# A change to a kernel

A Trainium2 kernel in Tile. Each change is traced through the code before it is run; then its result is given, and at the end why.

## The inputs

From the reference program:

~~~python
D_MODEL = 2048
BATCH = 1
SEQ = 512
DEPTH = 1
DEC_BATCH = 8
DEC_SEQ = 8
PAST_LEN = 512
PAGE_SIZE = 128
RET_HEADS = 4
RET_DK = 256
RET_DV = 256
RET_WIDTH = RET_HEADS * RET_DV
RET_CHUNK = 128
NSA_HEADS = 16
NSA_KV = 4
NSA_REP = NSA_HEADS // NSA_KV
HEAD_DIM = 64
NSA_WIDTH = NSA_HEADS * HEAD_DIM
CMP_LEN = 32
CMP_STRIDE = 16
CMP_HIDDEN = 256
SEL_BLK = 64
SEL_TOPK = 16
WINDOW = 512
WIN_QBLK = 128
SEL_QBLK = 32
SCALE = HEAD_DIM ** -0.5
D_MIX = RET_WIDTH + NSA_WIDTH
SPLITS = (RET_HEADS * RET_DK, RET_HEADS * RET_DK, RET_WIDTH, RET_WIDTH, NSA_WIDTH, 6 * NSA_KV * HEAD_DIM, 3 * NSA_HEADS)
D_IN = sum(SPLITS)
D_FF = 5632
CONV_W = 3
EPS = 1e-6
kernel_name = 'retnet_nsa_hymba_convffn_step'
_drawn_inputs = setup_inputs
def setup_inputs(seed: int = 0) -> dict:
    key = jax.random.key(seed)
    ks = iter(jax.random.split(key, 32))
    def nrm(shape, scale):
        return jax.random.normal(next(ks), shape, jnp.float32) * scale
    n_pages = PAST_LEN // PAGE_SIZE
    n_used = DEC_BATCH * n_pages
    n_pool = n_used + max(1, n_used // 4)
    win_buf = min(WINDOW, PAST_LEN)
    L = DEPTH
    return {
        'x_prompt': nrm((BATCH, SEQ, D_MODEL), 1.0),
        'x_sample': nrm((DEC_BATCH, DEC_SEQ, D_MODEL), 1.0),
        'cache_kv': nrm((L, n_pool, PAGE_SIZE, 4, NSA_KV, HEAD_DIM), 1.0),
        'cache_win': nrm((L, DEC_BATCH, win_buf, 2, NSA_KV, HEAD_DIM), 1.0),
        'state_ret': nrm((L, DEC_BATCH, RET_HEADS, RET_DK, RET_DV), 0.5),
        'state_conv': nrm((L, DEC_BATCH, CONV_W - 1, 2 * D_FF), 1.0),
        'page_table': jax.random.permutation(next(ks), n_pool)[:n_used].reshape(DEC_BATCH, n_pages).astype(jnp.int32),
        'g_attn': 1.0 + nrm((L, D_MODEL), 0.1),
        'w_in': nrm((L, D_MODEL, D_IN), D_MODEL ** -0.5),
        'q_norm': 1.0 + nrm((L, HEAD_DIM), 0.1),
        'k_norm_cmp': 1.0 + nrm((L, HEAD_DIM), 0.1),
        'k_norm_slc': 1.0 + nrm((L, HEAD_DIM), 0.1),
        'k_norm_win': 1.0 + nrm((L, HEAD_DIM), 0.1),
        'cmp_pe': nrm((L, 2, CMP_LEN, HEAD_DIM), 0.5),
        'cmp_w1': nrm((L, 2, CMP_LEN, HEAD_DIM, CMP_HIDDEN), (CMP_LEN * HEAD_DIM) ** -0.5),
        'cmp_b1': nrm((L, 2, CMP_HIDDEN), 0.01),
        'cmp_w2': nrm((L, 2, CMP_HIDDEN, HEAD_DIM), CMP_HIDDEN ** -0.5),
        'cmp_b2': nrm((L, 2, HEAD_DIM), 0.01),
        'ret_gn': 1.0 + nrm((L, RET_HEADS, RET_DV), 0.1),
        'w_out': nrm((L, D_MIX, D_MODEL), D_MIX ** -0.5),
        'g_ffn': 1.0 + nrm((L, D_MODEL), 0.1),
        'w_up': nrm((L, D_MODEL, 2 * D_FF), D_MODEL ** -0.5),
        'conv_w': nrm((L, CONV_W, 2 * D_FF), CONV_W ** -0.5),
        'conv_b': nrm((L, 2 * D_FF), 0.01),
        'w_down': nrm((L, D_FF, D_MODEL), D_FF ** -0.5),
    }
def setup_inputs(seed=0):
    import zlib
    import numpy as np
    out = dict(_drawn_inputs(seed))
    spreads = {}
    factors = {'q_norm': 3.494, 'k_norm_cmp': 8.0, 'cmp_b1': 8.0, 'cmp_b2': 8.0, 'conv_b': 8.0}
    for name, (base, spread) in spreads.items():
        noise = np.random.default_rng([zlib.crc32(name.encode()), seed]).standard_normal(out[name].shape)
        drawn = base * np.exp(spread * noise) if base else spread * noise
        out[name] = __import__('jax').numpy.asarray(drawn.astype(out[name].dtype))
    for name, factor in factors.items():
        out[name] = (out[name] * factor).astype(out[name].dtype)
    return out
~~~

## The kernel

This version passes the check below. Parts that the changes do not touch are left out, as marked.

~~~python
from collections import deque
from contextlib import ExitStack
import numpy as np
import concourse.bass as bass
from concourse import mybir
from concourse.bass import ds
F32 = mybir.dt.float32
F32R = mybir.dt.float32r
I32 = mybir.dt.int32
AF = mybir.ActivationFunctionType
ALU = mybir.AluOpType
AX = mybir.AxisListType
PSUM = bass.MemoryType.PSUM
DRAM = bass.MemoryType.DRAM
NT = 576
NP = 512
HB = 288
D_FF = 5632
EPS = 1e-6
FW = 594
XB = ((0, 2), (2, 2), (4, 4), (8, 4), (12, 4))
WAIT, NOW, PAUSE = object(), object(), object()
# ... lines 23 to 26 left out
class Stream:
# ... lines 28 to 35 left out
        self.late = None
        self.rest = []
        self.raw_bufs = raw_bufs
        self.ahead = ahead
        self.parts = {}
        self.last_use = {}
    def add(self, key, ap, shape, sub):
        if key not in self.raws:
            self.raws[key] = (ap, shape)
            self.raw_order.append(key)
        self.chunks.append((key, sub))
        self.last_use[key] = len(self.chunks) - 1
        return len(self.chunks) - 1
    def load(self, rows=None):
        key = self.raw_order[self.loaded]
        ap, shape = self.raws[key]
        t = self.k.wpool.tile([128] + list(shape), F32, name="raw", tag="raw", bufs=self.raw_bufs)
        rows = rows or shape[0]
        self.k.nc.sync.dma_start(out=t[:, :rows], in_=ap[:, :rows])
        if rows < shape[0]:
            self.rest.append((t[:, rows:], ap[:, rows:]))
        self.raw_tiles[key] = t
        self.loaded += 1
# ... lines 59 to 61 left out
    def _prep(self):
        key, sub = self.chunks[self.prepped]
        if key not in self.raw_tiles:
            self._lo()
        while key not in self.raw_tiles:
            self.load()
        src = sub(self.raw_tiles[key])
# ... lines 69 to 71 left out
            both = tile("whi", 64 + w)
# ... lines 73 to 75 left out
        else:
            hi, lo = self.parts[self.prepped] = (tile("whi", w), tile("wlo", w))
        self.k.nc.scalar.activation(hi, src, AF.Copy)
        self._lo()
        self.late = (hi, lo, src)
        self.prepped += 1
    def _lo(self):
        if self.late:
            hi, lo, src = self.late
# ... lines 85 to 87 left out
        done = sum(1 for q in self.raw_order[:self.loaded] if self.last_use[q] < self.split)
# ... lines 89 to 96 left out
    def prep_to(self, n):
        while self.prepped < min(len(self.chunks), n):
            self._prep()
        if self.prepped == len(self.chunks):
            self._lo()
# ... lines 102 to 104 left out
        self.written, self.read = {}, {}
        self.last = 0.0
        self.busy = []
    def issue(self, eng, outs, ins, cost, dma=0.0):
# ... lines 109 to 138 left out
class Engine:
    def __init__(self, eng, clock, name, cost):
        self._eng, self._clock, self._name, self._cost = eng, clock, name, cost
    def __getattr__(self, f):
# ... lines 143 to 146 left out
        def call(*a, **kw):
            dma = f == "dma_start"
            c = 0.0 if dma else self._cost(f, a, kw)
            outs = [kw["out"] if "out" in kw else a[0]] + [kw[n] for n in ("accum_out",) if n in kw]
# ... lines 151 to 207 left out
        self.pool, self.clock, self.bufs, self.rings = pool, clock, bufs, {}
    def tile(self, shape, dtype, name, tag=None, bufs=None):
        kw = {} if bufs is None else {"bufs": bufs}
        t = self.pool.tile(shape, dtype, name=name, **({} if tag is None else {"tag": tag}), **kw)
        ring = self.rings.setdefault(tag or name, deque())
        ring.append(t.tensor.name)
        if len(ring) > (bufs or self.bufs):
            old, c = ring.popleft(), self.clock
            c.read[t.tensor.name] = max(c.read.get(old, 0.0), c.written.get(old, 0.0))
        return t
class Thread:
    def __init__(self, gen, time, last):
        self.gen, self.time, self.last, self.eng, self.done = gen, time, last, "pe", False
class Kern:
# ... lines 222 to 224 left out
        self.threads = []
        self.flags = set()
        self.free = {}
        self.slots = {}
        self.held = set()
    def pool(self, es, name, bufs=1, **kw):
        return Pool(es.enter_context(self.tc.tile_pool(name=name, bufs=bufs, **kw)), self.clock, bufs)
    def spawn(self, gen, now=False, first=False):
        k = self.clock
        th = Thread(gen, k.last + 180, k.last)
        self.threads.insert(0, th) if first else self.threads.append(th)
        if now:
            self.step(th)
        return th
    def join(self, *ths):
        while not all(t.done for t in ths):
            yield WAIT
    def step(self, th):
        k = self.clock
        while True:
# ... lines 245 to 253 left out
            now = k.at["pe"]
# ... lines 255 to 280 left out
    def pump(self):
        k = self.clock.at
        for _ in range(6):
            if max(k["dve"], k["act"]) - k["pe"] > self.backlog:
                return
            for th in list(self.threads):
                if self.runs(th) and self.step(th):
                    break
            else:
                return
    backlog = 5000.0
    def until(self, ok):
        idle = 0
        while not ok():
            th = min(self.threads, key=lambda t: t.time)
            self.clock.at["pe"] = max(self.clock.at["pe"], th.time)
            idle = 0 if self.step(th) else idle + 1
            if idle > 2000 * (len(self.threads) + 1):
                raise RuntimeError("threads wait for what never comes")
# ... lines 300 to 308 left out
    def act(self, out, in_, func=AF.Copy, **kw):
        return self.nc.scalar.activation(out, in_, func, **kw)
    def sub(self, out, a, b):
        return self.nc.vector.tensor_tensor(out, a, b, ALU.subtract)
    def split(self, hi, lo, src):
        self.act(hi, src)
        self.sub(lo, src, hi.bitcast(F32))
    def split_ps(self, hi, lo, src, p):
        self.held.add(p.tensor.name)
        return self.spawn(self._split(hi, lo, src, p), first=True)
    def split_sb(self, hi, lo, src):
        return self.spawn(self._split(hi, lo, src), first=True)
    def _split(self, hi, lo, src, p=None):
# ... lines 322 to 327 left out
    def mm(self, out, l, r, start, stop, **kw):
        self.nc.tensor.matmul(out, l, r, start=start, stop=stop, **kw)
# ... lines 330 to 336 left out
    def z(self, name="z"):
        return self.zpool.tile([128, NT], F32, name=name, tag="z")
# ... lines 339 to 371 left out
    def zp(self):
        free = self.slot_free("zp")
        t = self.ps("zp")
        self.clock.read[t.tensor.name] = free
        return t
    @staticmethod
    def halves(ps):
        return ps.rearrange("p (a b) -> p a b", a=2)[:, :, :HB]
    @staticmethod
    def h2(t):
        return t.rearrange("p (a b) -> p a b", a=2)
    def dram(self, name, shape):
        return self.dpool.tile(list(shape), F32, name=name)
    def gemm(self, tiles, on_kt=None, before=None, ahead=None):
        outs = [self.zp() for _ in tiles]
        nq = len(tiles[0][0])
        for q in range(nq):
            parts = [self.st.get(t[0][q]) for t in tiles]
            for i in range(4):
                if before:
                    before(tiles[0][2][4 * q + i])
                for t, o, (hi, lo) in zip(tiles, outs, parts):
                    kt = t[2][4 * q + i]
                    ahi, alo = self.acts[kt] if t[3] is None else t[3][kt]
                    M = t[1]
                    first = q == 0 and i == 0
                    last = q == nq - 1 and i == 3
# ... lines 399 to 414 left out
    def add_tile(self, w, kts, c0, M, key):
        ids = []
        for h in range(len(kts) // 8):
            r = kts[8 * h] * 128
            ap = w[r:r + 1024, c0:c0 + M].rearrange("(k p) c -> p k c", p=128)
            for s in range(2):
                ids.append(self.st.add((key, c0, r), ap, (8, M), lambda t, s=s: t[:, 4 * s:4 * s + 4, :]))
        return ids
# ... lines 423 to 431 left out
    def consts(self, xp):
# ... lines 433 to 439 left out
        load = nc.gpsimd.dma_start
        load(out=rows[0:16], in_=v("g_ffn", 128))
        load(out=rows[16:24], in_=a["ret_gn"].rearrange("l h (r c) -> (l h r) c", c=128))
        load(out=rows[24:28], in_=a["cmp_b1"].rearrange("l c (r p) -> (l c r) p", p=128))
# ... lines 444 to 448 left out
        load(out=rows[34:66], in_=a["cmp_pe"].rearrange("l c (k t) d -> (l c k) (t d)", t=2))
        self.page = cp.tile([1, 32], I32, name="page")
        load(out=self.page, in_=a["page_table"].rearrange("b p -> (b p)").rearrange("(o n) -> o n", o=1))
        self.eps = cp.tile([128, 1], F32, name="eps")
        nc.vector.memset(self.eps, EPS)
        self.half = cp.tile([128, 2], F32, name="half")
# ... lines 455 to 459 left out
        self.vec = cp.tile([128, 82], F32, name="vec")
# ... lines 461 to 470 left out
        self.act(out, in_, AF.Sqrt, scale=1.0 / n, bias=self.eps[:in_.shape[0]])
        self.nc.vector.reciprocal(out, out)
    def x_start(self, xp):
        nc, a = self.nc, self.a
        self.xs, self.xT, self.xblock = [], [], {}
        for b, (k, n) in enumerate(XB):
            c = slice(128 * k, 128 * (k + n))
# ... lines 478 to 483 left out
            if b == 0:
                self.st.load(4)
                self.st.load(4)
# ... lines 487 to 492 left out
    def x_tile(self, kt):
        nc = self.nc
        b, i = self.xblock[kt]
# ... lines 496 to 499 left out
        if i == 0:
            if self.px:
                self.done(self.px)
            self.px = self.ps("fa")
# ... lines 504 to 511 stand in the diff
        self.act(xt[:, NP:], self.px[:, 64 * i:64 * i + 64])
        self.act(hi, xt, scale=g)
        nc.vector.scalar_tensor_tensor(lo, xt, g, hi.bitcast(F32), op0=ALU.mult, op1=ALU.subtract)
        self.acts[kt] = (hi, lo)
        dst = self.dram(f"xT{kt}", (128, NT))
        nc.gpsimd.dma_start(out=dst, in_=xt)
        self.xT.append(dst)
        for _ in range(2):
            if self.sums and kt:
                self.x_sum(*self.sums.pop(0))
    def x_sum(self, b, t):
        x, d = self.xs[b]
        src, o = (x[:, t], self.ss[:, t, b:b + 1]) if t < 4 else (d, self.ssd[:, b:b + 1])
        j = self.junk[t in (1, 4)][:src.shape[0], :src.shape[1]]
        if t in (1, 4):
            self.act(j, src, AF.Square, accum_out=o)
        else:
            self.nc.vector.scalar_tensor_tensor(j, src, 1.0, src, op0=ALU.mult, op1=ALU.mult, accum_out=o)
    def x_norm(self):
        nc = self.nc
        r = self.cpool.tile([128, 5], F32, name="xr")
        nc.vector.tensor_reduce(out=r[:, 0:4], in_=self.ss, axis=AX.X, op=ALU.add)
        nc.vector.tensor_reduce(out=r[:64, 4:5], in_=self.ssd, axis=AX.X, op=ALU.add)
# ... lines 535 to 537 left out
    def x_rstd(self, r):
# ... lines 539 to 541 left out
        self.act(self.rstd[:, :NP], p)
# ... lines 543 to 545 left out
    def ev(self, ps, M=128, scale=None):
# ... lines 547 to 554 left out
    def gates_done(self, ps):
        nc = self.nc
        z, t = self.z(), self.z("zl")
        tt = nc.vector.tensor_tensor
# ... lines 559 to 609 left out
    def norm_heads(self, z, g):
        sq = self.z("sq")
# ... lines 612 to 637 left out
        elif kind in ("k_cmp", "v_cmp"):
# ... lines 639 to 683 left out
        self.spawn(gen, now=True, first=True)
    def compress(self):
        nc, a = self.nc, self.a
        kv = a["cache_kv"][0].rearrange("n (p t) k g d -> n p t k (g d)", t=2)
        with ExitStack() as es:
# ... lines 689 to 711 left out
            order = [(c, s) for c in range(2) for s in range(9)]
# ... lines 713 to 718 left out
                w = [pool.tile([128, 16, 128], F32R, name=f"w1{i}", tag=f"w1{i}{ht}") for i in "hl"]
# ... lines 720 to 735 left out
            for c in range(2):
                for ch in range(3):
# ... lines 738 to 746 left out
                    if ch == 2:
                        while not (f"xc{c}0" in self.flags and f"xc{c}1" in self.flags):
                            yield WAIT
                        xr = [self.z("xr") for _ in range(2)]
# ... lines 751 to 775 left out
                    for ht in range(2):
                        while (c, ht) not in w1:
                            yield WAIT
                        whi, wlo = w1[c, ht]
# ... lines 780 to 802 left out
    def cmp_post(self, c, ch, hid, w2):
# ... lines 804 to 813 left out
        if c == 0:
            sq = self.z("sq")
# ... lines 816 to 886 left out
    def att_group(self, pool, st, g, dc, blk):
        nc = self.nc
        gp, gl = g // 2, g % 2
        hs = slice(64 * gl, 64 * gl + 64)
        def load(kind, n):
            ld = pool.tile([128, 512], F32, name="ld", tag="ld", bufs=3)
            if kind == "v":
                nc.sync.dma_start(out=ld[:, :256].rearrange("p (a b) -> p a b", a=4),
                                  in_=self.vs[n, gp].rearrange("p (a b) -> p a b", a=4)[:, :, hs])
            elif kind == "q":
                for s in range(2):
                    nc.sync.dma_start(out=ld[64 * s:64 * s + 64],
                                      in_=self.qs[2 * g + n // 2][64 * (n % 2):64 * (n % 2) + 64])
            else:
                for s in range(2):
                    nc.sync.dma_start(out=ld[64 * s:64 * s + 64], in_=self.ks[n, gp][hs])
            return ld
# ... lines 904 to 1001 left out
        pl = pool.tile([128, 512], F32R, name="pl", tag="pl", bufs=2)
# ... lines 1003 to 1036 left out
        self.spawn(self.att_values(pool, st, g, r, half, spans, P, m, ths), first=True)
# ... lines 1038 to 1052 left out
        self.act(m, m, scale=-1.0)
# ... lines 1054 to 1095 left out
        vb, ph, pl = st["c", g]
# ... lines 1097 to 1124 left out
            bias = pool.tile([128, 552 + 520], F32, name="bias")
# ... lines 1126 to 1128 left out
            gd = pool.tile([128, 3, 8], F32, name="gd")
# ... lines 1130 to 1147 left out
            def load(b, n, br):
                t = pool.tile([128, 4, 256], F32, name=f"r{n}", tag=f"r{n}", bufs=2)
                if br == 0:
                    for i in range(4):
                        r = nc.sync.value_load(self.page[0:1, 4 * b + i:4 * b + i + 1], min_val=0,
                                               max_val=a["cache_kv"].shape[1] - 1)
                        nc.sync.dma_start(out=t[:, i], in_=kv[ds(r, 1), :, 2 + n].rearrange("o p c -> (o p) c"))
                        yield PAUSE
                else:
                    nc.sync.dma_start(out=t, in_=win[b, :, :, n])
                st["r", n, br, b] = t
# ... lines 1159 to 1176 left out
    def dec_scores(self, pool, st, b, bias, qf, kn, gd, md):
# ... lines 1178 to 1183 left out
        late = []
# ... lines 1185 to 1221 left out
        self.spawn(self.dec_values(pool, st, b, P, m, late, mr, gd, md), first=True)
    def dec_bias(self, P, p, bias, m, br, hf, w):
# ... lines 1224 to 1226 left out
        add = lambda c0, c1, col: self.nc.vector.tensor_tensor_reduce(
# ... lines 1228 to 1233 left out
    def dec_values(self, pool, st, b, P, m, late, mr, gd, md):
# ... lines 1235 to 1237 left out
        mm = pool.tile([128, 3], F32, name="mm", tag="mm", bufs=2)
# ... lines 1239 to 1304 left out
    def ret_done(self, kind, h, half, ps):
# ... lines 1306 to 1311 left out
        if kind in "qk":
# ... lines 1313 to 1318 left out
            tt = nc.vector.tensor_tensor
# ... lines 1320 to 1356 left out
    def ret_head(self, pool, h, zeta, bm, xi, dmk, qx):
# ... lines 1358 to 1472 left out
        sq = [self.z("sq") for _ in range(2)]
# ... lines 1474 to 1513 left out
    def ret_samples(self, pool, h, fx, kd, sd, vd, bm, qx, ths):
# ... lines 1515 to 1562 left out
        nc.vector.tensor_tensor(t, od[0:64], t, ALU.add)
# ... lines 1564 to 1568 left out
        self.act(ss, ss, AF.Sqrt, scale=1.0 / 256, bias=self.eps[:64])
        yield "dve", ss
        nc.vector.reciprocal(ss, ss)
        nc.vector.tensor_scalar(t, t, ss, None, op0=ALU.mult)
# ... lines 1573 to 1581 left out
        yield from self.ret_gate(pool, h, od, NP)
    def ret_state(self, h, b, S, p, load_state):
        sn = self.z("sn")[:, :512]
        yield "dve", p
        self.nc.vector.scalar_tensor_tensor(sn, S[b].rearrange("p a b -> p (a b)"), GAM[h] ** 8, p,
                                            op0=ALU.mult, op1=ALU.add)
        self.done(p)
        self.nc.gpsimd.dma_start(out=self.a["ret_sample"][0, b, h].rearrange("(k p) e -> p k e", p=128),
                                 in_=sn.rearrange("p (k e) -> p k e", k=2))
# ... lines 1591 to 1597 stand in the diff
        queue.dma_start(out=x, in_=self.mix[:, kt])
        yield "act", lo
        self.act(hi, x)
        yield "dve", hi
        self.sub(lo, x, hi.bitcast(F32))
        self.mixs[kt] = (hi, lo)
    def mixed(self, kt):
        self.until(lambda: kt in self.mixs)
    def load_heads(self):
        for h in range(4):
            while not (f"mix{h}0" in self.flags and f"mix{h}{NP}" in self.flags):
                yield WAIT
            for e in range(2):
                self.spawn(self.load_mix(2 * h + e, self.nc.gpsimd), now=True)
            yield NOW
    def xload(self, ot, pool, tags):
        if ot < 16:
            x = pool.tile([128, NT], F32, name="xr", tag=tags[ot % 2])
            self.nc.sync.dma_start(out=x, in_=self.xT[ot])
            return x
    def part_done(self, ot, ps, x):
        h = self.z("hx")
        self.nc.vector.tensor_tensor(self.h2(h), self.halves(ps), self.h2(x), ALU.add)
# ... lines 1621 to 1646 stand in the diff
        pool = self.fpool
        self.cw = pool.tile([128, 4, 88], F32, name="cw")
        for j in range(4):
            t = self.z("cwr")
# ... lines 1651 to 1655 left out
            nc.vector.tensor_copy(self.cw[:, j], p[:, :88])
            yield 0
        self.prev = pool.tile([128, 88, 16], F32, name="prev")
        src = a["state_conv"][0].rearrange("b r (f p) -> f (b r) p", p=128)
        for i in range(11):
            t = self.z("pvr")
            for j in range(8):
                nc.sync.dma_start(out=t[16 * j:16 * j + 16, :128], in_=src[8 * i + j])
            yield t
            p = yield from self.want("fa")
# ... lines 1666 to 1730 stand in the diff
        d = self.dram(f"ct{f}{s}", (126, 128))
        nc.gpsimd.dma_start(out=d, in_=t)
        cols = slice((44 * s + f - n + 1) * 128, (44 * s + f + 1) * 128)
        d = d.rearrange("(k j) p -> k j p", j=7)[:, :n]
# ... lines 1735 to 1758 stand in the diff
        nc.sync.dma_start(out=a["y_sample"].rearrange("b t d -> (b t) d")[:, c], in_=yd)
        yield 0
    def run(self):
        tc, nc, a = self.tc, self.nc, self.a
        with ExitStack() as es:
            pool = lambda n: self.pool(es, n)
            self.dpool = es.enter_context(tc.tile_pool(name="scr", bufs=1, space=DRAM))
# ... lines 1766 to 1773 stand in the diff
            w_in, w_out, w_up, w_down = a["w_in"][0], a["w_out"][0], a["w_up"][0], a["w_down"][0]
            K16 = list(range(16))
            plan = []
            for kind in ("k_cmp", "v_cmp"):
# ... lines 1778 to 1785 left out
            for h in range(4):
                for kind, c0 in (("q", 0), ("k", 1024), ("v", 2048)):
                    for half in range(2):
                        plan.append(("ret", kind, (h, half), c0 + 256 * h + 128 * half))
            rg = [("ret", "g", (h, half), 3072 + 256 * h + 128 * half) for h in range(4) for half in range(2)]
            plan += rg
            pair = list(zip(plan, self.add_pair(w_in, K16, plan[0][3], plan[1][3], "in")))
            turned = K16[8:] + K16[:8]
# ... lines 1794 to 1806 stand in the diff
                self.consts(xp)
                self.x_start(xp)
                self.x_tile(0)
                self.x_tile(1)
                self.st.prep_to(1)
                self.x_tile(2)
                self.st.prep_to(2)
                norm = []
                def before(kt):
                    if kt == 12:
                        norm.append(self.x_norm())
                    if 3 <= kt + 2 < 16:
                        self.x_tile(kt + 2)
                    if kt == 15:
                        self.x_rstd(norm[0])
                    if kt % 4 < 2:
                        self.st.prep_to(2 * (kt // 4) + kt % 4 + 3)
                    elif kt % 4 == 2:
                        self.st._lo()
                first = self.gemm([(ids, 128, K16, None) for p, ids in pair], before=before, ahead=1)
                self.done(self.px)
                self.more_consts()
            mid = es.enter_context(ExitStack())
            self.ppool = self.pool(mid, "nsa", side="right")
# ... lines 1831 to 1842 left out
            self.mix = self.dram("mix", (128, 16, NT))
            for (p, ids), ps in zip(pair, first):
                self.add_post(self.kv_done(p[1], p[2], ps))
            self.spawn(self.background())
            self.mixs = {}
            def take(kt):
                if kt > 7:
                    self.spawn(self.load_mix(kt, nc.sync), now=True, first=True)
            for n, (p, ids) in enumerate(jobs):
                last = n == len(jobs) - 1
                if last:
                    self.until(lambda: "dec" in self.flags)
                    self.spawn(self.load_heads())
                ps, = self.gemm([(ids, 48 if p[0] == "gates" else 128, turned if last else K16, None)],
                                on_kt=take if last else None)
                if p[0] == "kv":
                    self.add_post(self.kv_done(p[1], p[2], ps))
                elif p[0] == "gates":
                    self.add_post(self.gates_done(ps))
                elif p[0] == "q":
# ... lines 1863 to 1865 left out
            x = [self.xload(ot, pp, ("cos", "sin")) for ot in range(2)]
            for ot in range(16):
                ps, = self.gemm([(outs[0][ot], 128, list(range(8, 16)), self.mixs)], before=self.mixed)
                self.part_done(ot, ps, x.pop(0))
# ... lines 1870 to 1934 stand in the diff
            ap = w[512 * c:512 * c + 512, 256 * o2:256 * o2 + 256].rearrange("(k p) c -> p k c", p=128)
            for s in range(2):
                ids.append(self.st.add(("down", c, o2), ap, (4, 256), lambda t, s=s: t[:, :, 128 * s:128 * s + 128]))
        return ids
def constants():
# ... lines 1940 to 1943 left out
    inv = f(1) / np.power(10000.0, ls.astype(np.float64)).astype(f)
    pos = np.concatenate([np.arange(NP), np.tile(NP + np.arange(8), 8)]).astype(f)
    ang = (pos[None] * inv[:, None]).astype(f).astype(np.float64)
# ... lines 1947 to 1976 left out
_INS = ['x_prompt', 'x_sample', 'cache_kv', 'cache_win', 'state_ret', 'state_conv', 'page_table', 'g_attn', 'w_in',
        'q_norm', 'k_norm_cmp', 'k_norm_slc', 'k_norm_win', 'cmp_pe', 'cmp_w1', 'cmp_b1', 'cmp_w2', 'cmp_b2',
        'ret_gn', 'w_out', 'g_ffn', 'w_up', 'conv_w', 'conv_b', 'w_down']
_OUTS = [('y_prompt', (1, 512, 2048)), ('y_sample', (8, 8, 2048)), ('kv_prompt', (1, 1, 512, 4, 4, 64)),
         ('kv_sample', (1, 8, 8, 4, 4, 64)), ('win_prompt', (1, 1, 512, 2, 4, 64)),
         ('win_sample', (1, 8, 512, 2, 4, 64)), ('ret_prompt', (1, 1, 4, 256, 256)),
         ('ret_sample', (1, 8, 4, 256, 256)), ('conv_prompt', (1, 1, 2, 11264)), ('conv_sample', (1, 8, 2, 11264))]
def kernel(**inputs):
# ... lines 1985 to 1991 stand in the diff
        aps[name] = nc.dram_tensor(name, x.shape, mybir.dt.from_np(x.dtype), kind="ExternalInput").ap()
    for name, shape in _OUTS:
        aps[name] = nc.dram_tensor(name, shape, F32, kind="ExternalOutput").ap()
# ... lines 1995 to 1997 left out
    return tuple(r.results[0][name] for name, _ in _OUTS)
~~~

## The check

Each version is built for the chip and then run in the instruction-level simulator with its race detector on. The run must end, and the outputs must be finite and agree with the reference within bounds. A version can fail by a data race, a semaphore race, a deadlock, NaN or inf, wrong values, a read of memory that it has not written, or a refusal by the build. The simulator fills memory that was never written with NaN and refuses most reads of bytes that still belong to an earlier tile. Tile gives a tile its slot at its first write; tiles of one tag take their slots in the order in which the code first writes them, while other ready work may be reordered; a deadlock over slots is found when the kernel is built. The race detector takes semaphore waits and drains, with what follows from them, as order. Queue order serves between TensorE's matmuls and transposes, except in the row-tile case below; on another engine it does not order a compute instruction's write after an earlier compute instruction's read, whatever the distance. It also counts as data races, when nothing orders them, two engines on one PSUM bank and 32-partition quadrant, reads included; two matmuls from different row tiles of one tiling mode into one bank and quadrant; and two Pool instructions in which different Q7 cores both read or both write the same 16 partitions, the cores being counted from each operand's start partition. A wait on an engine's compute instruction covers its earlier compute instructions. Most reads of SBUF or PSUM bytes last written under another tensor's name are refused, padding included.

## Change 1, to the kernel above

~~~diff
--- before.py
+++ after.py
@@ -504,8 +504,7 @@
             self.held.add(self.px.tensor.name)
             for n in range(XB[b][1]):
                 self.tr(self.px[:, 64 * n:64 * n + 64], d[:, 128 * n:128 * n + 128])
-        hi = self.apool.tile([128, NT], F32R, name=f"ah{kt}", tag=f"ah{kt}")
-        lo = self.apool.tile([128, NT], F32R, name=f"al{kt}", tag=f"al{kt}")
+        hi, lo = self.slot(kt)
         xt = self.z("xt")
         g = self.vec[:, kt:kt + 1]
         self.act(xt[:, :NP], p)
@@ -1591,7 +1590,10 @@
         if b + 3 < 8:
             load_state(b + 3)
     def slot(self, k):
-        return [self.apool.tile([128, NT], F32R, name=f"a{n}{k}", tag=f"a{n}{k}") for n in "hl"]
+        pool = self.apool if k < 8 else self.bpool
+        return [pool.tile([128, NT], F32R, name=f"a{n}{k}", tag=f"a{n}{k}") for n in "hl"]
+    def place(self, n, shape=(128, NT), name="pl"):
+        return self.apool.tile(list(shape), F32, name=name, tag=f"a{'hl'[n % 2]}{n // 2}")
     def load_mix(self, kt, queue):
         hi, lo = self.slot(kt)
         x = lo.bitcast(F32)
@@ -1621,26 +1623,42 @@
         self.nc.gpsimd.dma_start(out=self.xT[ot], in_=h)
     def out_done(self, ot, ps, x):
         nc = self.nc
-        h = self.hT[:, ot]
+        i = ot % 8
+        h = x
         nc.vector.tensor_tensor(self.h2(h), self.halves(ps), self.h2(x), ALU.add)
+        nc.gpsimd.dma_start(out=self.xT[ot], in_=h)
+        X = self.z("X")
+        nc.vector.scalar_tensor_tensor(X, h, self.vec[:, 16 + ot:17 + ot], self.rstd, op0=ALU.mult, op1=ALU.mult)
+        lo, hi = X[:, :HB], X[:, HB:]
+        if ot < 8:
+            t = self.z("T12")
+            self.sub(t[:, :HB], hi, lo)
+            self.operand("B11", i, lo)
+            self.operand("T1", i, t[:, :HB])
+            self.halfway = X, t
+        else:
+            X0, t = self.halfway
+            u = self.z("T34")
+            self.sub(t[:, HB:], hi, t[:, :HB])
+            self.operand("T2", i, t[:, HB:])
+            self.sub(u[:, :HB], hi, X0[:, HB:])
+            self.operand("T3", i, u[:, :HB])
+            self.operand("B21", i, lo)
+            self.operand("B22", i, hi)
+            self.sub(u[:, HB:], lo, t[:, HB:])
+            self.operand("T4", i, u[:, HB:])
         sq = self.z("sq")
         self.act(sq, h, AF.Square)
-        if ot == 0:
-            nc.vector.tensor_copy(self.ssq, sq)
-        else:
-            nc.vector.tensor_tensor(self.ssq, self.ssq, sq, ALU.add)
-    def split_h(self, kt, k):
-        hi, lo = self.slot(k)
-        g = self.vec[:, 16 + kt:17 + kt]
-        self.act(hi, self.hT[:, kt], scale=g)
-        self.nc.vector.scalar_tensor_tensor(lo, self.hT[:, kt], g, hi.bitcast(F32), op0=ALU.mult, op1=ALU.subtract)
-        self.acts[kt] = (hi, lo)
-    def second_norm(self):
+        if self.ssq is not None:
+            nc.vector.tensor_tensor(sq, self.ssq, sq, ALU.add)
+        self.ssq = sq
+    def operand(self, name, i, src):
+        hi, lo = self.B[name]
+        self.split(hi[:, i], lo[:, i], src)
+    def second_norm(self, inv):
         def use(i, r):
-            if i:
-                self.nc.vector.tensor_copy(self.rstd[:, NP:NT], r[:, 64:128])
-            else:
-                self.nc.vector.tensor_copy(self.rstd[:, :NP], r)
+            c, r = (slice(NP, NT), r[:, 64:128]) if i else (slice(0, NP), r)
+            self.nc.vector.tensor_tensor(self.rstd[:, c], r, inv[:, c], ALU.mult)
         yield from self.norms([self.ssq], NT, self.ones, 2048, use)
     def ffn_consts(self):
         nc, a = self.nc, self.a
@@ -1666,65 +1684,167 @@
             self.tr(p[:, :128], t[:, :128])
             nc.vector.tensor_copy(self.prev[:, 8 * i:8 * i + 8].rearrange("p a b -> p (a b)"), p[:, :128])
             yield 0
-        self.U = [[pool.tile([128, FW], F32, name=f"u{i}{s}") for s in range(2)] for i in range(2)]
-        for i in range(2):
+    PRODUCTS = (("B11", 0, True), ("T2", 2, True), ("T1", 1, True), ("T3", 2, False),
+                ("B21", 0, False), ("B22", 1, False), ("T4", 2, False))
+    PLACES = {"A21": (0, 10), "A22": (2, 8), "S2": (4,), "A12": (6,)}
+    def weights(self, f, name):
+        m, k = int(name[1]) - 1, int(name[2]) - 1
+        c = D_FF * m + 128 * f
+        src = self.w_up[1024 * k:1024 * k + 1024, c:c + 128].rearrange("(k p) c -> p k c", p=128)
+        if name == "A11":
+            t = self.wpool.tile([128, 8, 128], F32, name="raw", tag="raw", bufs=2)
+            self.nc.sync.dma_start(out=t, in_=src)
+            self.W[f, name] = [t[:, 4 * s:4 * s + 4] for s in range(2)]
+        else:
+            t = self.W[f, name] = self.block(f, name)
             for s in range(2):
-                nc.gpsimd.memset(self.U[i][s][:, 0:2], 0.0)
-        yield 0
-    def conv(self, f, s, ps):
+                self.nc.sync.dma_start(out=t[s], in_=src[:, 4 * s:4 * s + 4])
+    def block(self, f, name):
+        p = self.PLACES[name]
+        return [self.place(p[f % len(p)] + s, (128, 4, 128), name.lower()) for s in range(2)]
+    def wsum(self, f, name):
+        w = self.W
+        out, x, y, op = {"S1": ("A21", "A21", "A22", ALU.add), "S2": (None, "S1", "A11", ALU.subtract),
+                         "S3": ("A11", "A22", "S2", ALU.subtract), "S4": ("S2", "A12", "S2", ALU.subtract)}[name]
+        w[f, name] = w[f, out] if out else self.block(f, name)
+        for o, a, b in zip(w[f, name], w[f, x], w[f, y]):
+            self.nc.vector.tensor_tensor(o, a, b, op)
+    OPERAND = ("A11", "S2", "S1", "S3", "A12", "S4", "A22")
+    def first_parts(self, f, i):
+        self.parts = []
+        for src in self.W[f, self.OPERAND[i]]:
+            hi = self.wpool.tile([128, 4, 128], F32R, name="whi", tag="whi", bufs=4)
+            self.act(hi, src)
+            self.parts.append((hi, src))
+    def second_parts(self):
+        for n, (hi, src) in enumerate(self.parts):
+            lo = self.wpool.tile([128, 4, 128], F32R, name="wlo", tag="wlo", bufs=4)
+            self.sub(lo, src, hi.bitcast(F32))
+            self.parts[n] = hi, lo
+    def product(self, i, parts):
+        name, bank, first = self.PRODUCTS[i]
+        if i == 0:
+            self.Z = [self.zp()]
+        elif i == 1:
+            self.Z.append(self.zp())
+        o = self.Z[bank // 2][:, 512 * (bank % 2):512 * (bank % 2) + HB]
+        bhi, blo = self.B[name]
+        for n, (w, x) in enumerate(((0, bhi), (0, blo), (1, bhi))):
+            for kt in range(8):
+                self.mm(o, parts[kt // 4][w][:, kt % 4], x[:, kt], first and n == 0 and kt == 0,
+                        n == 2 and kt == 7, skip_group_check=True)
+                if kt % 2:
+                    self.pump()
+    def bank(self, b):
+        return self.Z[b // 2][:, 512 * (b % 2):512 * (b % 2) + HB]
+    def u_part(self, s, half, src):
+        tt = self.nc.vector.tensor_tensor
+        U, r = self.U[s], self.rstd
+        if half == 0:
+            tt(U[:, 2:2 + HB], src, r[:, :HB], ALU.mult)
+        else:
+            n = NP - HB
+            tt(U[:, 2 + HB:2 + NP], src[:, :n], r[:, HB:NP], ALU.mult)
+            d = U[:, NP + 2:FW].rearrange("p (b i) -> p b i", i=10)
+            tt(d[:, :, 2:10], src[:, n:].rearrange("p (b t) -> p b t", b=8),
+               r[:, NP:NT].rearrange("p (b t) -> p b t", b=8), ALU.mult)
+    def u_prev(self, f, s):
+        d = self.U[s][:, NP + 2:FW].rearrange("p (b i) -> p b i", i=10)
+        self.nc.gpsimd.tensor_copy(d[:, :, 0:2], self.prev[:, 44 * s + f].rearrange("p (b r) -> p b r", b=8))
+    def evict(self, f, i):
+        tt = self.nc.vector.tensor_tensor
+        if i == 0:
+            z = self.z("su")
+            self.s1, self.u2 = z[:, :HB], z[:, HB:]
+            self.act(self.s1, self.bank(0))
+        elif i == 1:
+            tt(self.u2, self.bank(2), self.s1, ALU.add)
+        elif i == 3:
+            u3 = self.z("u3")[:, :HB]
+            tt(u3, self.bank(2), self.s1, ALU.add)
+            tt(u3, self.bank(1), u3, ALU.add)
+            self.u_part(1, 1, u3)
+            self.u_prev(f, 1)
+        elif i == 4:
+            self.u_part(0, 0, self.bank(0))
+            self.u_prev(f, 0)
+        elif i == 5:
+            tt(self.u2, self.bank(1), self.u2, ALU.add)
+            self.u_part(0, 1, self.u2)
+        elif i == 6:
+            tt(self.s1, self.bank(2), self.s1, ALU.add)
+            self.u_part(1, 0, self.s1)
+    def tap(self, f, s):
+        U, c, w = self.U[s], 44 * s + f, self.cw
+        self.act(self.C[s], U[:, 2:FW], AF.Identity, scale=w[:, 2, c:c + 1], bias=w[:, 3, c:c + 1])
+    def taps(self, f, s):
+        t, U, c, w = self.C[s], self.U[s], 44 * s + f, self.cw
+        for j in range(2):
+            self.nc.vector.scalar_tensor_tensor(t, U[:, j:j + FW - 2], w[:, j, c:c + 1], t, op0=ALU.mult, op1=ALU.add)
+    def gate(self, f):
         nc = self.nc
-        c = 44 * s + f
-        U = self.U[f % 2][s]
-        r = self.rstd
-        tt = nc.vector.tensor_tensor
-        d = U[:, NP + 2:FW].rearrange("p (b i) -> p b i", i=10)
-        tt(U[:, 2:2 + HB], ps[:, :HB], r[:, :HB], ALU.mult)
-        tt(U[:, 2 + HB:2 + NP], ps[:, 512:512 + NP - HB], r[:, HB:NP], ALU.mult)
-        tt(d[:, :, 2:10], ps[:, 512 + NP - HB:512 + HB].rearrange("p (b t) -> p b t", b=8),
-           r[:, NP:NT].rearrange("p (b t) -> p b t", b=8), ALU.mult)
-        nc.gpsimd.tensor_copy(d[:, :, 0:2], self.prev[:, c].rearrange("p (b r) -> p b r", b=8))
+        A, B = self.C
+        g = self.z("g")
+        nc.vector.tensor_tensor(g[:, :NP], A[:, :NP], B[:, :NP], ALU.mult)
+        d = lambda t: bass.AP(tensor=t.tensor, offset=t[:, NP + 2:NP + 3].offset, ap=[t.ap[0], [10, 8], [1, 8]])
+        nc.vector.tensor_tensor(g[:, NP:NT].rearrange("p (b t) -> p b t", b=8), d(A), d(B), ALU.mult)
+        nc.gpsimd.dma_start(out=self.gd[:, f], in_=g)
+    def keep_tail(self, f, s):
+        U = self.U[s]
         if f % 7 == 0:
             self.cst[s] = self.fpool.tile([128, 18, 7], F32, name="cst", tag=f"cst{s}", bufs=1)
         tail = bass.AP(tensor=U.tensor, offset=U[:, NP:NP + 1].offset, ap=[U.ap[0], [10, 9], [1, 2]])
-        nc.gpsimd.tensor_copy(self.cst[s][:, :, f % 7].rearrange("p (k r) -> p k r", r=2), tail)
-        self.convs.add((f, s))
-    def gated(self, f):
-        nc = self.nc
-        w, C = self.cw, []
-        for s in range(2):
-            while (f, s) not in self.convs:
-                yield WAIT
-            U, c = self.U[f % 2][s], 44 * s + f
-            t = self.fpool.tile([128, FW - 2], F32, name="C", tag=f"C{s}", bufs=1)
-            yield "act", U
-            self.act(t, U[:, 2:FW], AF.Identity, scale=w[:, 2, c:c + 1], bias=w[:, 3, c:c + 1])
-            yield "dve", t
-            for j in range(2):
-                nc.vector.scalar_tensor_tensor(t, U[:, j:j + FW - 2], w[:, j, c:c + 1], t, op0=ALU.mult, op1=ALU.add)
-            if s == 0:
-                yield "act", t
-                self.act(t, t, AF.Silu)
-            C.append(t)
-        A, B = C
-        g = self.z("g")
-        yield "dve", A, B
-        nc.vector.tensor_tensor(g[:, :NP], A[:, :NP], B[:, :NP], ALU.mult)
-        d = lambda t: bass.AP(tensor=t.tensor, offset=t[:, NP + 2:NP + 3].offset, ap=[t.ap[0], [10, 8], [1, 8]])
-        nc.vector.tensor_tensor(g[:, NP:NT].rearrange("p (b t) -> p b t", b=8), d(A), d(B), ALU.mult)
-        hi = self.fpool.tile([128, NT], F32R, name="gh", tag="gh", bufs=5)
-        lo = self.fpool.tile([128, NT], F32R, name="gl", tag="gl", bufs=5)
-        yield "act", g
-        self.act(hi, g)
-        yield "dve", hi
-        self.sub(lo, g, hi.bitcast(F32))
-        self.gs[f] = (hi, lo)
+        self.nc.gpsimd.tensor_copy(self.cst[s][:, :, f % 7].rearrange("p (k r) -> p k r", r=2), tail)
+    def convolve(self, f, i):
+        if f < 0:
+            return
+        if i == 0:
+            self.tap(f, 0)
+        elif i == 1:
+            self.tap(f, 1)
+            self.taps(f, 0)
+            for s in range(2):
+                self.keep_tail(f, s)
+            if f % 7 == 6 or f == 43:
+                for s in range(2):
+                    self.spawn(self.tails(f, s))
+        elif i == 2:
+            self.act(self.C[0], self.C[0], AF.Silu)
+        elif i == 3:
+            self.taps(f, 1)
+            self.gate(f)
+    def before_slot(self, f, i):
+        self.evict(*((f, i - 1) if i else (f - 1, 6))) if f or i else None
+        parts = self.parts
+        n = (f, i + 1) if i < 6 else (f + 1, 0)
+        if n[0] < 44:
+            self.first_parts(*n)
+        self.convolve(f - 1, i)
+        if n[0] < 44:
+            self.second_parts()
+        else:
+            self.st.prep_to(2)
+        if i == 0:
+            self.wsum(f, "S3")
+        elif i == 2:
+            self.wsum(f, "S4")
+        elif i == 4 and f < 43:
+            self.wsum(f + 1, "S1")
+        elif i == 5 and f < 43:
+            self.wsum(f + 1, "S2")
+        if f < 43:
+            for name in ((), ("A11",), ("A21", "A22"), (), ("A12",), (), ())[i]:
+                self.weights(f + 1, name)
+        elif i in (1, 4):
+            self.st.load()
+        return parts
     def tails(self, f, s):
         nc, a = self.nc, self.a
         n = f % 7 + 1
         yield self.cst[s]
         p = yield from self.want("fa", hold=True)
         self.tr(p[:126, :128], self.cst[s].rearrange("p k j -> p (k j)"))
-        t = self.fpool.tile([126, 128], F32, name="ct", tag="ct", bufs=2)
+        t = self.z("ct")[:126, :128]
         yield "act", p
         self.act(t, p[:126, :128])
         self.done(p)
@@ -1735,24 +1855,39 @@
         for rows, dst in ((slice(0, 2), a["conv_prompt"][0, 0]),
                           (slice(2, 18), a["conv_sample"][0].rearrange("b r c -> (b r) c"))):
             nc.gpsimd.dma_start(out=dst[:, cols].rearrange("k (j p) -> k j p", p=128), in_=d[rows])
+    def load_gated(self, q):
+        name = ("B11", "T2", "T1", "T3", "B21", "B22", "T4")[q % 7]
+        hi, lo = [self.bpool.tile([128, 4, NT], F32R, name=name + n, tag=name + n) for n in "hl"]
+        x = lo.bitcast(F32)
+        for i in range(4):
+            self.nc.sync.dma_start(out=x[:, i], in_=self.gd[:, 4 * q + i])
+        for i in range(4):
+            yield "act", lo
+            self.act(hi[:, i], x[:, i])
+            yield "dve", hi
+            self.sub(lo[:, i], x[:, i], hi.bitcast(F32)[:, i])
+        for i in range(4):
+            self.gs[4 * q + i] = (hi[:, i], lo[:, i])
+    def load_h(self, ot):
+        t = self.hT[ot] = self.place(ot, name="hT")
+        self.nc.sync.dma_start(out=t, in_=self.xT[ot])
     def down_done(self, ot, ps, last):
-        nc = self.nc
-        h = self.h2(self.hT[:, ot])
-        nc.vector.tensor_tensor(h, self.halves(ps), h, ALU.add)
+        h = self.h2(self.hT[ot])
+        self.nc.vector.tensor_tensor(h, self.halves(ps), h, ALU.add)
         if last:
             self.spawn(self.store_y(ot))
     def store_y(self, ot):
         nc, a = self.nc, self.a
-        h = self.hT[:, ot]
-        yt = self.fpool.tile([128, 4, 128], F32, name="yt", tag="yt", bufs=2)
-        yd = self.fpool.tile([64, 128], F32, name="yd", tag="yd", bufs=2)
+        h = self.hT[ot]
         p = yield from self.want("fa")
         for t in range(4):
             self.tr(p[:, 128 * t:128 * t + 128], h[:, 128 * t:128 * t + 128])
+        yt = self.z("yt")[:, :512].rearrange("p (a b) -> p a b", a=4)
         self.act(yt, p.rearrange("p (a b) -> p a b", a=4))
         yield 0
         p = yield from self.want("fa")
         self.tr(p[:64, :128], h[:, NP:NT])
+        yd = self.z("yd")[:64, :128]
         nc.vector.tensor_copy(yd, p[:64, :128])
         c = slice(128 * ot, 128 * ot + 128)
         nc.sync.dma_start(out=a["y_prompt"][0, :, c].rearrange("(t p) c -> p t c", p=128), in_=yt)
@@ -1766,8 +1901,10 @@
             self.psum = es.enter_context(tc.tile_pool(name="ps", bufs=1, space=PSUM))
             self.cpool = pool("consts")
             self.wpool = pool("w")
+            self.zpool = self.pool(es, "zs", 8)
             self.apool = pool("acts")
-            self.zpool = self.pool(es, "zs", 8)
+            lower = es.enter_context(ExitStack())
+            self.bpool = self.pool(lower, "actsb")
             es.enter_context(tc.manual_schedule())
             self.acts = [None] * 16
             self.st = Stream(self, 2, 4)
@@ -1794,13 +1931,9 @@
             jobs = [(p, self.add_tile(w_in, turned if p is plan[-1] else K16, p[3],
                                       48 if p[0] == "gates" else 128, "in")) for p in plan[2:]]
             outs = [[self.add_tile(w_out, list(range(k, k + 8)), 128 * o, 128, "out") for o in range(16)]
-                    for k in (8, 0)]
-            ups, downs = [], []
-            for f in range(44):
-                ups.append([self.add_tile(w_up, K16, c, 128, "up") for c in (128 * f, D_FF + 128 * f)])
-                if f % 4 == 0 and f:
-                    downs.append(self.add_down(w_down, f // 4 - 1))
-            downs.append(self.add_down(w_down, 10))
+                    for k in (8,)]
+            late = {o: self.add_tile(w_out, K16[:8], 128 * o, 128, "out") for i in range(8) for o in (i, i + 8)}
+            self.w_up = w_up
             self.rstd = self.cpool.tile([128, NT], F32, name="rstd")
             with ExitStack() as xs:
                 xp = self.pool(xs, "xp", side="right")
@@ -1870,65 +2003,96 @@
                 x.append(self.xload(ot + 2, pp, ("cos", "sin")))
             self.drain()
             mid.close()
-            self.finish(es, outs[1], ups, downs)
+            lower.close()
+            self.finish(es, late, w_down)
     def background(self):
         yield from self.compress()
         yield from self.attend()
         yield from self.decode()
         yield from self.retention()
-    def finish(self, es, outs, ups, downs):
+    def finish(self, es, outs, w_down):
         nc, a = self.nc, self.a
         self.fpool = self.pool(es, "ffn", side="right")
-        self.hT = self.fpool.tile([128, 16, NT], F32, name="hT")
-        self.ssq = self.fpool.tile([128, NT], F32, name="ssq", tag="C0", bufs=1)
+        self.bpool = self.pool(es, "big", side="right")
         self.spawn(self.ffn_consts())
-        self.cst = [None, None]
-        x = [self.xload(ot, self.fpool, ("x0", "C1")) for ot in range(2)]
-        K16 = list(range(16))
-        for ot in range(16):
-            free = (lambda kt: kt < 7 and self.split_h(kt + 8, kt)) if ot == 15 else None
-            ps, = self.gemm([(outs[ot], 128, K16[:8], self.mixs)], on_kt=free, before=self.mixed)
-            self.out_done(ot, ps, x.pop(0))
-            x.append(self.xload(ot + 2, self.fpool, ("x0", "C1")))
-            if ot < 8:
-                self.split_h(ot, ot + 8)
-        self.split_h(15, 7)
-        norm = self.spawn(self.second_norm(), first=True)
-        self.gs, self.convs = {}, set()
+        self.cst, self.ssq, self.W = [None, None], None, {}
+        self.B = {name: [self.bpool.tile([128, 8, HB], F32R, name=name + n, tag=name + n) for n in "hl"]
+                  for name, _, _ in self.PRODUCTS}
+        order = [o for i in range(8) for o in (i, i + 8)]
+        def xload(n):
+            if n < 16:
+                x = self.z("xr")
+                nc.sync.dma_start(out=x, in_=self.xT[order[n]])
+                return x
+        def free(kt):
+            if kt == 0:
+                self.weights(0, "A11")
+                self.weights(0, "A21")
+            elif kt == 1:
+                self.weights(0, "A22")
+            elif kt == 3:
+                self.weights(0, "A12")
+            elif kt == 6:
+                self.U = [self.place(12 + s, (128, FW), "u") for s in range(2)]
+                for U in self.U:
+                    nc.gpsimd.memset(U[:, 0:2], 0.0)
+            elif kt == 7:
+                self.C = [self.place(14 + s, (128, FW - 2), "C") for s in range(2)]
+                self.first_parts(0, 0)
+                self.second_parts()
+                self.wsum(0, "S1")
+                self.wsum(0, "S2")
+        x = xload(0)
+        for n, ot in enumerate(order):
+            last = n == 15
+            ps, = self.gemm([(outs[ot], 128, list(range(8)), self.mixs)], on_kt=free if last else None,
+                            before=self.mixed)
+            nx = xload(n + 1)
+            self.out_done(ot, ps, x)
+            x = nx
+        inv = self.z("inv")
+        nc.vector.reciprocal(inv, self.rstd)
+        norm = self.spawn(self.second_norm(inv), first=True)
+        self.gs, self.hT = {}, {}
+        self.gd = self.dram("gd", (128, 44, NT))
+        self.st = Stream(self, 2, 4)
+        downs = [[self.add_tile(w_down, list(range(8 * c, 8 * c + 8)), 128 * ot, 128, "down") for ot in range(16)]
+                 for c in range(5)]
+        downs.append([[j] for j in self.add_down(w_down, 10)])
         win = a["win_sample"].rearrange("l b t k g d -> (l b) t (k g d)")
-        rest = None
         for f in range(44):
-            for s in range(2):
-                ps, = self.gemm([(ups[f][s], 128, K16, None)])
-                if f == 0 and s == 0:
+            for i in range(7):
+                if f == 0 and i == 4:
                     self.until(lambda: norm.done and not self.threads)
-                self.conv(f, s, ps)
-                if s == 0:
-                    self.until(lambda: rest is None or rest.done)
-                    rest = self.spawn(self.gated(f), first=True)
-            if f % 7 == 6:
-                for s in range(2):
-                    self.spawn(self.tails(f, s))
+                parts = self.before_slot(f, i)
+                self.product(i, parts)
+                if f == 43 and i in (0, 1):
+                    self.spawn(self.load_gated(i), now=True)
             if 2 <= f < 18:
                 b, t = (f - 2) // 2, 252 * (f % 2)
                 nc.gpsimd.dma_start(out=win[b, t:t + 252],
                                     in_=a["cache_win"][0, b, 8 + t:260 + t].rearrange("t k g d -> t (k g d)"))
-            if f % 4 == 0 and f:
-                self.down(f // 4 - 1, downs)
-        self.until(lambda: rest.done)
-        for s in range(2):
-            self.spawn(self.tails(43, s))
-        self.down(10, downs)
+        self.evict(43, 6)
+        for i in range(4):
+            self.convolve(43, i)
+        self.down(downs)
         self.drain()
-    def down(self, c, downs):
-        acts = [self.gs[4 * c + i] for i in range(4)]
-        first = [[0, 1]] if c == 10 else [[0], [1]]
-        for ots in first + [[ot] for ot in range(2, 16)]:
-            tiles = self.gemm([([downs[c][ot]], 128, [0, 1, 2, 3], acts) for ot in ots])
-            for ot, ps in zip(ots, tiles):
-                self.down_done(ot, ps, c == 10)
-        for i in range(4):
-            self.gs.pop(4 * c + i)
+    def down(self, downs):
+        nq = 2
+        for ot in range(2):
+            self.load_h(ot)
+        for c in range(6):
+            kts = list(range(8 * c, min(8 * c + 8, 44)))
+            self.until(lambda: kts[-1] in self.gs)
+            for ots in ([[0, 1]] if c == 5 else [[0], [1]]) + [[ot] for ot in range(2, 16)]:
+                tiles = self.gemm([(downs[c][ot], 128, kts, self.gs) for ot in ots])
+                for ot, ps in zip(ots, tiles):
+                    self.down_done(ot, ps, c == 5)
+                    if c == 0 and ot + 2 < 16:
+                        self.load_h(ot + 2)
+                if ots[-1] in (3, 7) and nq < 11:
+                    self.spawn(self.load_gated(nq), now=True)
+                    nq += 1
     def add_down(self, w, c):
         ids = []
         for o2 in range(8):
@@ -1985,7 +2149,7 @@
     import concourse.bacc as _bacc
     import concourse.tile as _tile
     from concourse.bass_utils import run_bass_kernel_spmd as _run
-    nc = _bacc.Bacc("TRN2", target_bir_lowering=False, num_devices=1)
+    nc = _bacc.Bacc("TRN2", target_bir_lowering=False, num_devices=1, dynamic_dma_scratch_size=8192)
     arrays, aps = {}, {}
     for name, x in [(n, np.ascontiguousarray(inputs[n])) for n in _INS] + list(constants().items()):
         arrays[name] = x
~~~

### Trace

1. Hunks in order.
 - `x_tile`: tiles come from `slot(kt)`.
 - `slot`: k<8 uses `apool`, otherwise `bpool`. New `place` puts F32 tiles on tags `ah0..al7`.
 - `out_done`: h stays in x and goes to `xT[ot]`. X, T1..T4 and B operands are made, and `ssq` becomes a chain of z tiles.
 - `second_norm(inv)`: rescales `rstd`.
 - `conv`/`gated` give way to a seven-product scheme on PSUM banks 0, 1, 2 of two `zp` tiles, with single U and C.
 - `tails`, `store_y`: staging moves to z tiles.
 - `load_gated`, `load_h`, `down`: gated values return from DRAM `gd`.
 - `run`: pool order, `lower`, `late`. `finish` is rewritten.
 - `Bacc`: scratch 8192.

2. Is the seven-product algebra right? X rows 0..7 give B11=lo, B12=hi; rows 8..15 give B21, B22. T1=B12-B11, T2=B22-T1, T3=B22-B12. `self.sub(u[:, HB:], lo, t[:, HB:])` gives B21-T2, the negated T4. Weights: S1=A21+A22, S2=S1-A11, S3=A22-S2=A11-A21, S4=A12-S2. Bank 0 holds P(A11,B11), later plus P(A12,B21): C11. Bank 2 holds P(S2,T2)+P(S3,T3), then plus A22 times the negated T4. Bank 1 holds P(S1,T1), then plus P(S4,B22). `evict` 3: bank2+s1+bank1 = C22. `evict` 5: bank1+u2 = C12. `evict` 6: bank2+s1 = C21. All four match, signs included.

3. PSUM flags. `first and n == 0 and kt == 0` starts banks 0, 2, 1 at i=0, 1, 2. i=3..6 do not start, so their written bits persist and they add. The PSUM page allows a synchronised read in the middle of a group. No other group opens in those banks before their last product. The read of bank 0 (`evict` 0) comes before product 4 in code, bank 2 (`evict` 1) before product 3, bank 1 (`evict` 3) before product 5. Each is a tile access that Tile orders. Z[0] is last read at `evict` 5 and Z[1] at `evict(f-1, 6)`, which is emitted before product(f,1) allocates.

4. Weight lifetimes, f=0. `free(0)` loads A11 (raw) and A21 (places 0, 1), `free(1)` A22 (2, 3), `free(3)` A12 (6, 7). S2 takes 4, 5 at kt 7, U 12, 13 at kt 6, C 14, 15 at kt 7. Each names the tags `ah{kt}`, `al{kt}` of a mix tile whose matmuls are earlier in the gemm, if `on_kt` follows the matmuls; that line is left out, though its old use `split_h(kt + 8, kt)` had the same need.

5. Middle trip, f=5. i=0: parts of S2 are taken, then S3 overwrites A11, whose parts were taken at (4,6). i=1: parts of S1; A11(6) loads into the other raw slot. i=2: parts of S3, then S4 overwrites S2; A21(6), A22(6) go to the other parity. i=3: parts of A12. i=4: parts of S4, then S1(6), then A12(6) loads. i=5: parts of A22(5), then S2(6). No operand is overwritten before its hi and lo. `whi`/`wlo` hold 4 against 2 in use and 2 being made.

6. Last trip, f=43. `st.load()` at i=1 takes the raw slot of A11(42), and i=4 that of A11(43), whose S3 parts were taken at i=2. At i=6 `prep_to(2)` needs two `whi`, and product 5's are free. `parts` was captured beforehand.

7. U and C are single now: is U overwritten too soon? U[1] half 1 of f+1 is written in `before_slot(f+1,4)`. Its last readers, `taps(f,1)` at i=3 and `keep_tail` at i=1, precede. U[0] is first written again at i=5, after `taps(f,0)` at i=1. U is full: memset 0:2, 2..514, then 8 blocks of 2+8 up to 594. C is 592 wide; `d(A)` ends at 514+70+7=591.

8. Norm. X carries the old `rstd`. `inv` is its reciprocal, taken before the thread, and `rstd = r * inv` cancels it. The first read of the new `rstd` is `u_part` in `evict` 3 at (0,4), after `until(lambda: norm.done and not self.threads)`, which also finishes `prev` and `cw`.

9. z slots, 8 of one tag. At an odd out_done there may be x, nx, X0, T12, old ssq, one tile of `ffn_consts`, X, T34: eight. `sq` comes next; does it deadlock? X0, T12, X and T34 have had their last reads by then (`operand` reads are immediate), so a slot frees. If slots went strictly round, an extra tile from the thread would make `sq` ask for the slot of x while reading x. The Tile description speaks of a free pool, under which this closes. This is the narrowest point on slots. `su` lives through one f beside u3, g and two ct: five.

10. Gated values. g fills all 576 columns and goes to `gd[:, f]`; the DRAM tile is tracked. `load_gated(0)` follows product(43,0), the last reader of B11, and (1) follows the last of T2. [4,576] and [8,288] are both 9216 bytes. In `down`, q=2,3 load in c=0, 4,5 in c=1, up to 10 in c=4. q=7 reuses B11, read only in c=0; q=9 reuses T1, whose q=2 was read in c=1. `until` covers each c.

11. `load_h` takes tags 0..15 after all weights, U and C have been read. `xT[ot]` was written by `out_done` from GpSimd and is a tracked DRAM tile. `late` is added in the order 0, 8, 1, 9, as `order` consumes it. `downs[5]` is wrapped in lists and its key cannot collide with c0 multiples of 128.

12. `tails` for f=43 transposes all 7 columns of `cst` with two written in the newest tile. The tile, its name, tag and write set are as before, while the new `ct` target is written over its whole [126,128] before its DMA. The changed part adds no unwritten read.

13. Space in `finish`, bytes per partition: big 14*9216=129024; ffn 1408+5632+1024=8064; apool 16*2304 plus about 320 = 37184; zs 18432; w 8192+8192+8192=24576 if `whi` is 2048. Sum 217280. Limit about 221,000, which leaves about 3,700. Consts show rstd 2304, vec about 352, page 128, small ones about 100, plus identity at perhaps 512 and `ones`. That is within a few hundred bytes either way, and some consts lines are left out. The scratch setting looks sized for this sum. The total cannot be formed, so H remains a real chance.

14. Operands. GpSimd touches only SBUF (`u_prev`, `keep_tail`, memset). Each DVE op has one PSUM input. `s1` from PSUM is written by ScalarE to SBUF.

15. Weighing. No ordering, aliasing or value fault is found. The riskiest new access is the in-place U/C and weight-block reuse; it closes by the slot order in `before_slot`, where `convolve` at i=3 precedes `evict` 3 at i=4. Remaining doubts are the SBUF sum first, then the z slots. The expected result is a pass.

Verdict before the run: it passes the check (chance of passing: 70 in 100).

### Result

The version passed the check. It also gave the right result on a Trainium2 chip.

## Why change 1 passed

A near version read memory that it had not written, or went out of bounds:

~~~text
RuntimeError: Attempt to read data for sbuf tensor prev_17158 (id: 2038) accessed memory that's potentially conflicting with
  - S1_15927 (line 211, 
~~~

From that version to this one:

~~~diff
--- before.py
+++ after.py
@@ -2064,5 +2064,5 @@
             for i in range(7):
                 if f == 0 and i == 4:
-                    self.until(lambda: norm.done)
+                    self.until(lambda: norm.done and not self.threads)
                 parts = self.before_slot(f, i)
                 self.product(i, parts)
~~~

The place where the near version breaks is the first read of `self.prev`. `ffn_consts` is a spawned thread that fills `self.prev` in `for i in range(11)`, yielding as it goes. At f=0, i=4, `before_slot` calls `evict(0, 3)`, whose `self.u_prev(f, 1)` reads `self.prev[:, 44]`. That block is written only in the thread's pass i=5 (columns 40 to 47). The code must therefore have traced that write earlier.

`self.until(lambda: norm.done and not self.threads)` ensures it: it steps until every thread has ended. The near version tests only `norm.done`. The norm thread is spawned with `first=True`, so it can finish while `ffn_consts` still runs. Its message reports a read of `prev_17158` conflicting with `S1_15927`: bytes that `prev` had not yet written, likely still those of an earlier tile of that name. The message is cut off and does not name the reading instruction, so `u_prev` is the likely reader. The refusal rule is the check's own. Tile orders a read only after writes already traced, so no semaphore could repair a read placed too early in the code.

The same stop also puts the new `rstd` in place before its first use in `u_part`, and `cw` before `tap(0, 0)`, which comes at f=1. The version passed the simulator and gave the right result on the chip.

The trace in hindsight. Step 8 decided it: it names the `until` and says it "also finishes `prev` and `cw`", though it does not follow `u_prev` to column 44. Step 15 picks the U, C and weight-block reuse as the riskiest access; the near run points to step 8's line instead. Step 14 is false in "Each DVE op has one PSUM input": `wsum` and `taps` have none, so the bound is at most one. Step 12 leans on the old code for the unwritten `cst` columns. Steps 4 and 13 rested on left-out lines, and step 9 on a free-pool reading. The result settles the doubts of steps 9 and 13: the z slots did not deadlock and the SBUF sum fitted. The byte sum of 217280 and the margin of about 3,700 before consts recount correctly.

To carry over. When a change moves the first use of tiles that a background thread fills, check that the code waits for that thread itself, not only for another one, before the first read is traced.
